# Filler matmuls on the tensor engine ahead of each step's first projection, with a per-step count

A Trainium2 kernel in raw Bass, reviewed for correctness before it was run.

## The reference

~~~python
import jax
import jax.numpy as jnp
from jax import lax
import numpy as np
D_MODEL = 1024
BATCH = 1
SEQ = 256
DEPTH = 2
GRID_W = 64
CTX_LEN = 256
N_EVEN = (DEPTH + 1) // 2
N_ODD = DEPTH // 2
N_MOD = 9
D_FF = 2816
D_POOL = D_MODEL // 4
POOL_WINDOWS = (2, 4, 8, 16)
N_POOL_GROUPS = len(POOL_WINDOWS)
POOL_GROUP_DIM = D_POOL // N_POOL_GROUPS
D_HGRN = D_MODEL - D_POOL
HGRN_HEAD_DIM = 128
N_HGRN_HEADS = D_HGRN // HGRN_HEAD_DIM
HGRN_CHUNK = 64
D_IN_AB = D_POOL + 5 * D_HGRN
D_GMLP = D_MODEL
GMLP_CHUNK = 128
GMLP_GROUP_DIM = 128
N_GMLP_GROUPS = D_GMLP // GMLP_GROUP_DIM
EPS = 1e-6
kernel_name = 'hybrid_pool_hgrn2_gmlp_macaron_dit'
def rms_norm(x, g):
    xf = x.astype(jnp.float32)
    y = xf * lax.rsqrt(jnp.mean(xf * xf, axis=-1, keepdims=True) + EPS)
    return (y * g.astype(jnp.float32)).astype(x.dtype)
def layer_norm(x, g, b):
    xf = x.astype(jnp.float32)
    xc = xf - jnp.mean(xf, axis=-1, keepdims=True)
    y = xc * lax.rsqrt(jnp.mean(xc * xc, axis=-1, keepdims=True) + EPS)
    return (y * g.astype(jnp.float32) + b.astype(jnp.float32)).astype(x.dtype)
def adaln(x, g, mod, s):
    return rms_norm(x, g) * (1 + mod[:, :, 3 * s + 1]) + mod[:, :, 3 * s]
def gate_of(mod, s):
    return mod[:, :, 3 * s + 2]
def swiglu(h, w1, w3, w2):
    return (jax.nn.silu(h @ w1) * (h @ w3)) @ w2
def centred_mean(x, w):
    L = x.shape[-2]
    cs = jnp.cumsum(x.astype(jnp.float32), axis=-2)
    cs = jnp.concatenate([jnp.zeros_like(cs[..., :1, :]), cs], axis=-2)
    t = jnp.arange(L)
    lo = jnp.clip(t - w // 2, 0, L)
    hi = jnp.clip(t - w // 2 + w, 0, L)
    total = jnp.take(cs, hi, axis=-2) - jnp.take(cs, lo, axis=-2)
    count = (hi - lo).astype(jnp.float32)[:, None]
    return (total / count).astype(x.dtype)
def pool_mixer(xa, w_pool, scale, on_grid):
    B, L, _ = xa.shape
    if on_grid:
        rows = L // GRID_W
        xr = xa.reshape(B, rows, GRID_W, D_POOL)
    else:
        xr = xa
    groups = jnp.split(xr, N_POOL_GROUPS, axis=-1)
    y = jnp.stack([centred_mean(g, w) - g for g, w in zip(groups, POOL_WINDOWS)], axis=-2)
    y = jnp.einsum('...gc,gcd->...gd', y, w_pool)
    return y.reshape(B, L, D_POOL) * scale
def split_heads(a):
    B, L, _ = a.shape
    return a.reshape(B, L, N_HGRN_HEADS, HGRN_HEAD_DIM).transpose(0, 2, 1, 3).astype(jnp.float32)
def hgrn_prep(p, lb):
    q, v, f_fwd, f_bwd, g = jnp.split(p, 5, axis=-1)
    q = split_heads(jax.nn.silu(q)) * (HGRN_HEAD_DIM ** -0.5)
    v = split_heads(v)
    dirs = []
    for f, lbd in ((f_fwd, lb[0]), (f_bwd, lb[1])):
        lbh = lbd.astype(jnp.float32).reshape(1, N_HGRN_HEADS, 1, HGRN_HEAD_DIM)
        forget = lbh + (1 - lbh) * jax.nn.sigmoid(split_heads(f))
        dirs.append((1 - forget, jnp.log(forget)))
    return q, v, dirs, g
def hgrn_chunk_scan(q, k, v, logf, s0):
    B, H, L, _ = q.shape
    n = L // HGRN_CHUNK
    def to_chunks(a):
        return jnp.moveaxis(a.reshape(B, H, n, HGRN_CHUNK, a.shape[-1]), 2, 0)
    mask = jnp.tril(jnp.ones((HGRN_CHUNK, HGRN_CHUNK), dtype=bool))[:, :, None]
    def step(S, inp):
        qc, kc, vc, lf = inp
        b = jnp.cumsum(lf, axis=2)
        o_inter = jnp.einsum('bhjk,bhkv->bhjv', qc * jnp.exp(b), S)
        diff = b[:, :, :, None, :] - b[:, :, None, :, :]
        decay = jnp.exp(jnp.where(mask, diff, -jnp.inf))
        a = jnp.einsum('bhjk,bhjik,bhik->bhji', qc, decay, kc)
        o = o_inter + jnp.einsum('bhji,bhiv->bhjv', a, vc)
        b_last = b[:, :, -1:, :]
        S = jnp.exp(b[:, :, -1, :])[..., None] * S + jnp.einsum('bhik,bhiv->bhkv', kc * jnp.exp(b_last - b), vc)
        return S, o
    S, o = lax.scan(step, s0, (to_chunks(q), to_chunks(k), to_chunks(v), to_chunks(logf)))
    o = jnp.moveaxis(o, 0, 2).reshape(B, H, L, v.shape[-1])
    return o, S
def hgrn_readout(o, gate, g_norm, dtype):
    B, H, L, dv = o.shape
    o = o.transpose(0, 2, 1, 3)
    o = o * lax.rsqrt(jnp.mean(o * o, axis=-1, keepdims=True) + EPS)
    o = o.reshape(B, L, D_HGRN) * g_norm.astype(jnp.float32)
    return (o * jax.nn.silu(gate.astype(jnp.float32))).astype(dtype)
def hgrn_mixer(p_lat, p_ctx, lb, g_norm):
    q_l, v_l, dirs_l, gate_l = hgrn_prep(p_lat, lb)
    q_c, v_c, dirs_c, gate_c = hgrn_prep(p_ctx, lb)
    B = p_lat.shape[0]
    s0 = jnp.zeros((B, N_HGRN_HEADS, HGRN_HEAD_DIM, HGRN_HEAD_DIM), jnp.float32)
    o_lat = jnp.zeros_like(v_l)
    o_ctx = jnp.zeros_like(v_c)
    for d, reverse in enumerate((False, True)):
        def flip(a, reverse=reverse):
            return jnp.flip(a, axis=2) if reverse else a
        k_c, lf_c = dirs_c[d]
        k_l, lf_l = dirs_l[d]
        oc, s_ctx = hgrn_chunk_scan(flip(q_c), flip(k_c), flip(v_c), flip(lf_c), s0)
        ol, _ = hgrn_chunk_scan(flip(q_l), flip(k_l), flip(v_l), flip(lf_l), s_ctx)
        o_ctx = o_ctx + flip(oc)
        o_lat = o_lat + flip(ol)
    return (hgrn_readout(o_lat, gate_l, g_norm, p_lat.dtype),
            hgrn_readout(o_ctx, gate_c, g_norm, p_ctx.dtype))
def ab_mixer(h_lat, h_ctx, w_in, w_pool, pool_scale, lb, g_norm, w_out):
    p_lat = h_lat @ w_in
    p_ctx = h_ctx @ w_in
    a_lat = pool_mixer(p_lat[..., :D_POOL], w_pool, pool_scale, True)
    a_ctx = pool_mixer(p_ctx[..., :D_POOL], w_pool, pool_scale, False)
    b_lat, b_ctx = hgrn_mixer(p_lat[..., D_POOL:], p_ctx[..., D_POOL:], lb, g_norm)
    out_lat = jnp.concatenate([a_lat, b_lat], axis=-1) @ w_out
    out_ctx = jnp.concatenate([a_ctx, b_ctx], axis=-1) @ w_out
    return out_lat, out_ctx
def gmlp_mixer(h, w_in, ln_g, ln_b, w_s, b_s, w_out):
    B, L, _ = h.shape
    z = jax.nn.gelu(h @ w_in)
    u, v = jnp.split(z, 2, axis=-1)
    v = layer_norm(v, ln_g, ln_b)
    n = L // GMLP_CHUNK
    vr = v.reshape(B, n, GMLP_CHUNK, N_GMLP_GROUPS, GMLP_GROUP_DIM)
    sv = jnp.einsum('gpq,bnqgc->bnpgc', w_s, vr) + b_s.T[None, None, :, :, None]
    return (u * sv.reshape(B, L, D_GMLP)) @ w_out
def setup_inputs(seed: int = 0) -> dict:
    key = jax.random.key(seed)
    ks = jax.random.split(key, 23)
    D = D_MODEL
    def nrm(k, shape, scale):
        return jax.random.normal(k, shape, jnp.float32) * scale
    return {
        'x': nrm(ks[0], (BATCH, SEQ, D), 1.0),
        'c': nrm(ks[1], (BATCH, D), 1.0),
        'ctx': nrm(ks[2], (BATCH, CTX_LEN, D), 1.0),
        'c_ctx': nrm(ks[3], (D,), 1.0),
        'mod_w': nrm(ks[4], (DEPTH, D, N_MOD * D), 0.5 * D ** -0.5),
        'mod_b': nrm(ks[5], (DEPTH, N_MOD * D), 0.02),
        'norm_g': 1.0 + nrm(ks[6], (DEPTH, 3, D), 0.05),
        'ffn_w1': nrm(ks[7], (DEPTH, 2, D, D_FF), D ** -0.5),
        'ffn_w3': nrm(ks[8], (DEPTH, 2, D, D_FF), D ** -0.5),
        'ffn_w2': nrm(ks[9], (DEPTH, 2, D_FF, D), D_FF ** -0.5),
        'ab_w_in': nrm(ks[10], (N_EVEN, D, D_IN_AB), D ** -0.5),
        'pool_w': nrm(ks[11], (N_EVEN, N_POOL_GROUPS, POOL_GROUP_DIM, POOL_GROUP_DIM), POOL_GROUP_DIM ** -0.5),
        'pool_scale': 1.0 + nrm(ks[12], (N_EVEN, D_POOL), 0.05),
        'hgrn_lb': nrm(ks[13], (N_EVEN + 1, 2, D_HGRN), 1.0),
        'hgrn_norm_g': 1.0 + nrm(ks[14], (N_EVEN, D_HGRN), 0.05),
        'ab_w_out': nrm(ks[15], (N_EVEN, D_POOL + D_HGRN, D), (D_POOL + D_HGRN) ** -0.5),
        'gmlp_w_in': nrm(ks[16], (N_ODD, D, 2 * D_GMLP), D ** -0.5),
        'gmlp_ln_g': 1.0 + nrm(ks[17], (N_ODD, D_GMLP), 0.05),
        'gmlp_ln_b': nrm(ks[18], (N_ODD, D_GMLP), 0.02),
        'gmlp_w_s': nrm(ks[19], (N_ODD, N_GMLP_GROUPS, GMLP_CHUNK, GMLP_CHUNK), GMLP_CHUNK ** -0.5),
        'gmlp_b_s': 1.0 + nrm(ks[20], (N_ODD, N_GMLP_GROUPS, GMLP_CHUNK), 0.05),
        'gmlp_w_out': nrm(ks[21], (N_ODD, D_GMLP, D), D_GMLP ** -0.5),
        'final_g': 1.0 + nrm(ks[22], (D,), 0.05),
    }
def reference(x, c, ctx, c_ctx, mod_w, mod_b, norm_g, ffn_w1, ffn_w3, ffn_w2,
              ab_w_in, pool_w, pool_scale, hgrn_lb, hgrn_norm_g, ab_w_out,
              gmlp_w_in, gmlp_ln_g, gmlp_ln_b, gmlp_w_s, gmlp_b_s, gmlp_w_out, final_g):
    B = x.shape[0]
    lb_all = jnp.cumsum(jax.nn.softmax(hgrn_lb.astype(jnp.float32), axis=0), axis=0)
    xl, xc = x, ctx
    for i in range(DEPTH):
        ctx_live = any(j % 2 == 0 for j in range(i, DEPTH))
        mod_l = (jax.nn.silu(c) @ mod_w[i] + mod_b[i]).reshape(B, 1, N_MOD, D_MODEL)
        mod_c = (jax.nn.silu(c_ctx) @ mod_w[i] + mod_b[i]).reshape(1, 1, N_MOD, D_MODEL)
        xl = xl + 0.5 * gate_of(mod_l, 0) * swiglu(adaln(xl, norm_g[i, 0], mod_l, 0), ffn_w1[i, 0], ffn_w3[i, 0], ffn_w2[i, 0])
        if ctx_live:
            xc = xc + 0.5 * gate_of(mod_c, 0) * swiglu(adaln(xc, norm_g[i, 0], mod_c, 0), ffn_w1[i, 0], ffn_w3[i, 0], ffn_w2[i, 0])
        h_l = adaln(xl, norm_g[i, 1], mod_l, 1)
        if i % 2 == 0:
            e = i // 2
            h_c = adaln(xc, norm_g[i, 1], mod_c, 1)
            o_l, o_c = ab_mixer(h_l, h_c, ab_w_in[e], pool_w[e], pool_scale[e], lb_all[e], hgrn_norm_g[e], ab_w_out[e])
            xc = xc + gate_of(mod_c, 1) * o_c
        else:
            o = i // 2
            o_l = gmlp_mixer(h_l, gmlp_w_in[o], gmlp_ln_g[o], gmlp_ln_b[o], gmlp_w_s[o], gmlp_b_s[o], gmlp_w_out[o])
            if ctx_live:
                h_c = adaln(xc, norm_g[i, 1], mod_c, 1)
                o_c = gmlp_mixer(h_c, gmlp_w_in[o], gmlp_ln_g[o], gmlp_ln_b[o], gmlp_w_s[o], gmlp_b_s[o], gmlp_w_out[o])
                xc = xc + gate_of(mod_c, 1) * o_c
        xl = xl + gate_of(mod_l, 1) * o_l
        xl = xl + 0.5 * gate_of(mod_l, 2) * swiglu(adaln(xl, norm_g[i, 2], mod_l, 2), ffn_w1[i, 1], ffn_w3[i, 1], ffn_w2[i, 1])
        if ctx_live:
            xc = xc + 0.5 * gate_of(mod_c, 2) * swiglu(adaln(xc, norm_g[i, 2], mod_c, 2), ffn_w1[i, 1], ffn_w3[i, 1], ffn_w2[i, 1])
    return rms_norm(xl, final_g)
_drawn_inputs = setup_inputs
def setup_inputs(seed=0):
    import zlib
    import numpy as np
    out = dict(_drawn_inputs(seed))
    spreads = {}
    factors = {'ctx': 7.239,
     'c_ctx': 7.534,
     'pool_scale': 8.0,
     'hgrn_lb': 4.617,
     'hgrn_norm_g': 6.335,
     'gmlp_ln_g': 5.536,
     'gmlp_ln_b': 34.142,
     'gmlp_b_s': 5.619}
    for name, (base, spread) in spreads.items():
        noise = np.random.default_rng([zlib.crc32(name.encode()), seed]).standard_normal(out[name].shape)
        drawn = base * np.exp(spread * noise) if base else spread * noise
        out[name] = jnp.asarray(drawn.astype(out[name].dtype))
    for name, factor in factors.items():
        out[name] = (out[name] * factor).astype(out[name].dtype)
    return out
~~~

## The kernel before

This version passed the check below.

Parts that the change does not touch are left out, as marked.

~~~python
from contextlib import ExitStack
import numpy as np
import concourse.bass as bass
from concourse import mybir
F32 = mybir.dt.float32
F32R = mybir.dt.float32r
U8 = mybir.dt.uint8
ALU = mybir.AluOpType
ACT = mybir.ActivationFunctionType
AX = mybir.AxisListType
P = 128
D = 1024
KC = D // P
LAT = 256
CTX = 256
BOTH = LAT + CTX
FF = 2816
NF = FF // P
NF_FIRST = 12
POOL_TILES = 2
HEADS = 6
DH = 128
GRID_W = 64
PAD = 8
ROWS = LAT // GRID_W
RW = GRID_W + 2 * PAD
N_MOD = 9
GROUPS = 8
EPS = 1e-6
LEVELS = 8
SLOTS = 4
FIRST_PAIRS = KC
C_NORM, C_LB, C_HG, C_PS, C_C, C_CC, N_PAR = 0, 48, 72, 78, 80, 88, 96
# ... lines 34 to 57 left out
STEPS, N_PAIRS = plan()
JOBS = [(0, v, m) for m in (2, 3, 4) for v in (0, 1)] + [(0, 0, m) for m in range(5, 9)] \
    + [(1, 0, m) for m in range(9)]
JOBS_AT = {0: ((6, (0, 1)), (12, (2, 3))), 1: ((8, (6, 7)),), 3: ((8, (10, 11)),), 4: ((12, (14, 15)),), 6: ()}
JOBS_BEFORE = {0: (), 1: (4, 5), 2: (8, 9), 3: (), 4: (12, 13), 5: (16, 17), 6: (18,)}
# ... lines 63 to 66 left out
def _build(nc, t, stack):
    def sb(name, shape, dt=F32, within=stack):
        return within.enter_context(nc.sbuf_tensor(name, shape, dt))
    xT = sb("xT", [P, KC, BOTH])
    xn_hi = sb("xn_hi", [P, KC, BOTH], F32R)
    xn_lo = sb("xn_lo", [P, KC, BOTH], F32R)
    w_raw = sb("w_raw", [P, SLOTS, D])
    w_hi = sb("w_hi", [P, SLOTS, D], F32R)
    w_lo = sb("w_lo", [P, SLOTS, D], F32R)
    m_raw = sb("m_raw", [P, 2, 2, D])
    m_acc = sb("m_acc", [P, 2, D])
# ... lines 78 to 149 left out
    ps = stack.enter_context(nc.psum_tensor("ps", [P, 8, 512], F32))
    sem = {name: stack.enter_context(nc.semaphore(name)) for name in (
# ... lines 152 to 226 left out
    def _(sp):
# ... lines 228 to 231 left out
        sp.dma_start(xin[:, 2:4, :], t["ctx"].rearrange("(n p) d -> p n d", p=P)).then_inc(sem["xin_full"], 16)
        def load(n, slot, src, free=True):
            if free:
                sp.wait_ge(sem["lo_done"], n - (SLOTS - 1))
            dst = w_raw[:, slot, :]
            if len(src.shape) == 3:
# ... lines 238 to 245 left out
        for k in range(KC):
            for m in range(2):
                n = 2 * k + m
                load(n, n % SLOTS, first[k * P:(k + 1) * P, m * D:(m + 1) * D], free=n >= SLOTS)
                if n == SLOTS - 1:
                    sp.dma_start(masks_in[:, :, :], t["masks"]).then_inc(sem["tables"], 16)
                    sp.dma_start(inv_cnt[:, :, :], t["inv_cnt"]).then_inc(sem["tables"], 16)
        for s in STEPS:
            if s.kind == "ffn":
# ... lines 255 to 262 left out
                if s.pEnd == N_PAIRS:
                    sp.wait_ge(sem["tile_used"], 2 * s.pA + SLOTS)
                    sp.dma_start(g_out[:, :], t["final_g"][None, :].to_broadcast((P, D))).then_inc(sem["g_out_in"], 16)
                in_pairs(sp, s.pB, s.nf // 2, down)
            elif s.kind == "ab":
# ... lines 268 to 272 left out
                for i, c in enumerate(tiles):
                    load(2 * s.pA + i, (2 * s.pA + i) % SLOTS, cols(t["ab_w_in"], c))
                    if i == 2 * SLOTS - 1:
                        sp.wait_ge(sem["pool_w"], 1)
                        for g in range(4):
                            r = 64 * (g % 2)
                            sp.dma_start(pw[r:r + 64, g // 2, r:r + 64], t["pool_w"][g]).then_inc(sem["pool_w"], 16)
                for i in range(KC):
                    load(2 * s.pB + i, (2 * s.pB + i) % SLOTS, rows(t["ab_w_out"], i))
            else:
                def columns(l, parity, off=0):
# ... lines 284 to 286 left out
                for l in range(2):
                    columns(l, (s.pA + l) % 2)
                sp.wait_ge(sem["tile_used"], 2 * s.pA + SLOTS)
                sp.dma_start(ws[:, :, :], t["gmlp_w_s"].rearrange("g p q -> p g q")).then_inc(sem["gm_in"], 16)
                for dst, src in ((ln_g, t["gmlp_ln_g"]), (ln_b, t["gmlp_ln_b"]), (bs, t["gmlp_b_s"])):
# ... lines 292 to 302 left out
    def _(pool):
        pool.wait_ge(sem["act_setup"], 1)
        for n in range(SLOTS):
            pool.wait_ge(sem["hi_done"], n + 1)
            nc.gpsimd.tensor_tensor(w_lo[:, n, :], w_raw[:, n, :], w_hi[:, n, :].bitcast(F32), ALU.subtract).then_inc(sem["lo_done"], 1)
        pool.wait_ge(sem["tile_used"], 2 * FIRST_PAIRS + SLOTS)
        pool.sem_inc(sem["pool_held"], 1)
        def load(w, col, kk):
# ... lines 311 to 358 left out
        def split(pair):
            for j in range(2):
                slot = 2 * ((s.pA + pair) % 2) + j
                pool.wait_ge(sem["hi_done"], 2 * (s.pA + pair) + j + 1)
                nc.gpsimd.tensor_tensor(w_lo[:, slot, :], w_raw[:, slot, :], w_hi[:, slot, :].bitcast(F32),
                                        ALU.subtract).then_inc(sem["lo_done"], 1)
        for pair in (1, 2, 3):
# ... lines 366 to 381 left out
    def _(act):
        def split(n, slot):
            act.wait_ge(raw_full[slot], raw_count(n, slot))
            act.wait_ge(sem["tile_used"], n + 1)
            nc.scalar.activation(w_hi[:, slot, :], w_raw[:, slot, :], ACT.Copy).then_inc(sem["hi_done"], 1)
        def split_next(l, p0, parity):
            for j in range(2):
# ... lines 389 to 421 left out
        for l in range(1, FIRST_PAIRS):
            split_next(l, 0, l % 2)
        act.wait_ge(sem["tile_used"], 2 * FIRST_PAIRS + SLOTS)
        nc.scalar.activation(mod_row[:, D:2 * D].rearrange("p (a b) -> p a b", a=2), first_out(1), ACT.Copy).then_inc(sem["row_copied"], 1)
        for si, s in enumerate(STEPS):
            if s.kind == "ffn":
                if not (si == 1):
                    norm(NRM[si], EV_BEFORE[si], s.T, shift_of(mod_cols, s.layer, 6 * s.j, s.T),
                         U0[si])
                def up(l, parity):
                    split_next(l, s.pA, parity)
                    act.wait_ge(sem["tile_used"], (l + s.pA) * 2 + 1 + SLOTS)
                    act.wait_ge(sem["gated"], l + (s.q0 + 1))
                    nc.scalar.activation(act_s[:, parity, tok(s.T)], ps[:, 2 * parity, tok(s.T)],
# ... lines 436 to 445 left out
            elif s.kind == "ab":
                def split_pair(pair):
                    for j in range(2):
                        split(2 * (s.pA + pair) + j, 2 * ((s.pA + pair) % 2) + j)
                norm(NRM[si], EV_BEFORE[si], BOTH, shift_of(mod_cols, 0, 3, BOTH), U0[si], lambda: split_pair(1))
                def bank(pair, j):
                    return ps[:, 2 * ((s.pA + pair) % 2) + j, :]
                def projected(pair, j):
                    act.wait_ge(sem["tile_used"], 2 * (s.pA + pair) + SLOTS + 1 + j)
                def gathers(h, levels):
                    for L in levels:
                        B = 1 << (L - 1)
# ... lines 458 to 461 left out
                        else:
                            act.wait_ge(sem["k_upd"], 7 * h + L - 1)
                        nc.scalar.activation(as3(Kc[:, L, :], B), picked_k(h % 2, B, True), ACT.Copy).then_inc(sem["gathered"], 1)
                        if L == 1:
                            act.wait_ge(sem["q_init"], h + 1)
# ... lines 467 to 530 left out
                for c in range(KC):
                    publish(U0[si] + 16 + c, mix_hi[:, c, :])
                    if c == 3:
                        gate_sigmoid(2, 0)
# ... lines 535 to 540 left out
            else:
                norm(NRM[si], EV_BEFORE[si], LAT, shift_of(mod_cols, 1, 3, LAT), U0[si])
                act.wait_ge(sem["ws_t"], 1)
                nc.scalar.activation(wsT[:, :, :], ps[:, 5:7, :].rearrange("p a (g q) -> p (a g) q", q=P), ACT.Copy).then_inc(sem["wsT_done"], 1)
                def gelu(l, j):
                    act.wait_ge(sem["tile_used"], 2 * (s.pA + l) + (j + 1 + SLOTS))
                    if l < 4:
                        if l:
# ... lines 549 to 567 left out
                for g in range(GROUPS):
                    publish(U0[si] + 8 + g, xn_hi[:, g, 0:LAT])
                    if g in OUT_SPLITS:
                        l = OUT_SPLITS.index(g)
# ... lines 572 to 581 left out
    def _(dve):
# ... lines 583 to 587 left out
        def split(n, slot):
            dve.wait_ge(sem["hi_done"], n + 1)
            nc.vector.tensor_tensor(w_lo[:, slot, :], w_raw[:, slot, :], w_hi[:, slot, :].bitcast(F32),
                                    ALU.subtract).then_inc(sem["lo_done"], 1)
        def split_next(l, p0, parity):
# ... lines 593 to 657 left out
        def evict(ev, T, tiles, gates):
            per_bank = BOTH // T
            for d in range(KC):
                if d == KC - per_bank:
                    dve.wait_ge(sem["tile_used"], tiles + SLOTS)
                elif d % per_bank == 0:
                    dve.wait_ge(sem["y_ready"], Y0[ev] + d // per_bank + 1)
# ... lines 665 to 672 left out
        link(nc.vector.memset(eps[:, :], EPS))
        for s_, n_ in ((sem["tile_used"], SLOTS), (sem["gated"], 2), (sem["mod_red"], 2), (sem["acc_done"], 1)):
            dve.sem_inc(s_, n_)
        dve.wait_ge(sem["turned_in"], 1)
# ... lines 677 to 696 left out
        norm_rstd(0, BOTH, 0)
        dve.wait_ge(sem["lo_done"], SLOTS)
        for l in range(1, FIRST_PAIRS - 1):
            split_next(l, 0, l % 2)
# ... lines 701 to 705 left out
        split(2 * FIRST_PAIRS, 0)
        dve.wait_ge(sem["tile_used"], 2 * FIRST_PAIRS + SLOTS)
        nc.vector.tensor_copy(mod_row[:, 0:D].rearrange("p (a b) -> p a b", a=2), first_out(0)).then_inc(sem["row_copied"], 1)
        split(2 * FIRST_PAIRS + 1, 1)
# ... lines 710 to 718 left out
        for si, s in enumerate(STEPS):
            if s.kind == "ffn":
                m0 = 0 if s.j == 0 else 6
                if si != 1:
                    norm(NRM[si], s.T, shift_of(mod_cols, s.layer, m0 + 1, s.T), shift_of(mod_cols, s.layer, m0, s.T), U0[si])
                take_jobs(JOBS_BEFORE[si])
                def up(l, parity):
                    split_next(l, s.pA, parity)
                    dve.wait_ge(sem["silu_done"], l + (s.q0 + 1))
                    dve.wait_ge(sem["tile_used"], (l + s.pA) * 2 + 2 + SLOTS)
                    dve.wait_ge(sem["lo_done"], (l + s.pA) * 2 + 2)
                    nc.vector.tensor_tensor(hm[:, parity, tok(s.T)], act_s[:, parity, tok(s.T)], ps[:, 2 * parity + 1, tok(s.T)],
# ... lines 731 to 738 left out
            elif s.kind == "ab":
                norm(NRM[si], BOTH, shift_of(mod_cols, 0, 4, BOTH), shift_of(mod_cols, 0, 3, BOTH), U0[si])
                take_jobs(JOBS_BEFORE[si])
                nc.vector.memset(xp[:, :, :], 0.0)
# ... lines 743 to 759 left out
                def updates(h):
# ... lines 761 to 763 left out
                    for L in range(1, LEVELS):
                        B = 1 << (L - 1)
# ... lines 766 to 777 left out
                    dve.wait_ge(sem["k_upd"], 7 * h + 7)
                    k = picked_k(hp, P, False, True)
                    nc.vector.tensor_tensor(k, k, other_k(P, True), ALU.mult).then_inc(sem["k_final"], 1)
                def forget(h, j):
                    hp, c = h % 2, j * HEADS + h
# ... lines 783 to 813 left out
                def scaled_output(h):
# ... lines 815 to 817 left out
                    nc.vector.scalar_tensor_tensor(out=Os[:, h, :], in0=Os[:, h, :], scalar=par[:, C_HG + h:C_HG + h + 1],
                                                   in1=orstd, op0=ALU.mult, op1=ALU.mult).then_inc(sem["o_scaled"], 1)
                dve.wait_ge(sem["tile_used"], 2 * s.pA + SLOTS + 1)
                dve.wait_ge(sem["pool_w"], 1)
                nc.vector.tensor_copy(rows_of(xp, 0), bank(0, 0)[:, 0:LAT].rearrange("p (r c) -> p r c", r=ROWS)).then_inc(sem["pool_in"], 1)
# ... lines 823 to 845 left out
                gate(1, 1)
                u0 = U0[si] + 16
                def mixed(c):
                    slot_read(u0 + c)
# ... lines 850 to 874 left out
            else:
                norm(NRM[si], LAT, [mod_cols(1, 0, 4)], [mod_cols(1, 0, 3)], U0[si])
                take_jobs(JOBS_BEFORE[si])
                def turned(l):
# ... lines 879 to 895 left out
                for l in range(8):
# ... lines 897 to 906 left out
                    if l == 6:
# ... lines 908 to 911 left out
                        normalised(1)
                u0 = U0[si] + 8
                def gated(g):
                    dve.wait_ge(sem["sv_done"], g + 1)
                    slot_read(u0 + g)
                    bias = ap3(bs, D, g * P, (0, 2), (1, P))
                    link(nc.vector.tensor_tensor(sv[:, g % 2, :].rearrange("p (a b) -> p a b", a=2),
                                                 ps[:, g % 4, 0:LAT].rearrange("p (a b) -> p a b", a=2), bias, ALU.add))
                    nc.vector.tensor_tensor(tbuf[:, (u0 + g) % 3, :], sv[:, g % 2, :], Ug[:, g, :], ALU.mult).then_inc(sem["t_done"], 1)
                dve.wait_ge(sem["tile_used"], 2 * s.pB + SLOTS)
                gated(0)
                for g in range(GROUPS):
                    if g + 1 < GROUPS:
                        gated(g + 1)
                    publish(u0 + g, xn_hi[:, g, 0:LAT], xn_lo[:, g, 0:LAT])
                    if g in OUT_SPLITS:
                        l = OUT_SPLITS.index(g)
                        split_next(l, s.pB, (s.pB + l) % 2)
                split_next(3, s.pB, (s.pB + 3) % 2)
                evict(EV[si], LAT, 2 * s.pEnd, [mod_cols(1, 0, 5)])
        dve.wait_ge(sem["g_out_in"], 16)
        for n in range(2):
            dve.wait_ge(sem["out_rms"], n + 1)
            link(nc.vector.reciprocal(stat[:, 2 + n:3 + n], stat[:, n:n + 1]))
            nc.vector.scalar_tensor_tensor(out=yo[:, n, :], in0=out_rows(n), scalar=stat[:, 2 + n:3 + n], in1=g_out[:, :],
                                           op0=ALU.mult, op1=ALU.mult).then_inc(sem["yo_done"], 1)
    @block.tensor
    def _(pe):
        def product(out, st_hi, st_lo, mv_hi, mv_lo, start, stop, shared=False):
            nc.tensor.matmul(out, st_lo, mv_hi, start=start, stop=False, skip_group_check=shared)
            nc.tensor.matmul(out, st_hi, mv_lo, start=False, stop=False, skip_group_check=shared)
            return nc.tensor.matmul(out, st_hi, mv_hi, start=False, stop=stop, skip_group_check=shared)
        def tile_ready(n):
            pe.wait_ge(sem["lo_done"], n + 1)
        def project(n, slot, T):
            tile_ready(n)
            for k in range(KC):
                w = slice(k * P, (k + 1) * P)
                last = product(ps[:, slot, 0:T], w_hi[:, slot, w], w_lo[:, slot, w],
                               xn_hi[:, k, 0:T], xn_lo[:, k, 0:T], k == 0, k == KC - 1)
            last.then_inc(sem["tile_used"], 1)
        def project_first(n0, widths, xn0, per_chunk):
            for i in range(len(widths)):
                tile_ready(n0 + i)
            for k in range(KC):
                pe.wait_ge(sem["xn_done"], xn0 + (k + 1) * per_chunk)
                for i, T in enumerate(widths):
                    slot, w = (n0 + i) % SLOTS, slice(k * P, (k + 1) * P)
                    last = product(ps[:, slot, 0:T], w_hi[:, slot, w], w_lo[:, slot, w],
                                   xn_hi[:, k, 0:T], xn_lo[:, k, 0:T], k == 0, k == KC - 1, shared=True)
                    if k == KC - 1:
                        last.then_inc(sem["tile_used"], 1)
        def down(n, slot, T, hi, lo, start, stop):
            tile_ready(n)
            per_bank = BOTH // T
            for d in range(KC):
                w = slice(d * P, (d + 1) * P)
                last = product(y_at(T, d), w_hi[:, slot, w], w_lo[:, slot, w], hi, lo,
                               start and d % per_bank == 0, stop, shared=True)
                if stop and d % per_bank == per_bank - 1 and d < KC - 1:
                    last.then_inc(sem["y_ready"], 1)
            last.then_inc(sem["tile_used"], 1)
        def norm(nrm, T):
            for d in range(SQ_MMS):
                if d < SQ_MMS - 1:
                    pe.wait_ge(sem["sq_done"], 8 * nrm + d + 1)
                else:
                    pe.wait_ge(sem["sq_sum"], (KC - SQ_MMS) * (nrm + 1))
                nc.tensor.matmul(ps[:, ssq_bank(T), tok(T)], ones[:, :], square_at(d, T),
                                 start=(d == 0), stop=(d == SQ_MMS - 1)).then_inc(sem["sq_used"], 1)
        def take_jobs(jobs):
            if jobs:
                pe.wait_ge(sem["mod_fin"], jobs[0] + 1)
            for j in jobs:
                pe.wait_ge(sem["acc_done"], j + 2)
                for c in range(KC):
                    mm = nc.tensor.matmul(ps[:, 7, (j % 2) * KC + c:(j % 2) * KC + c + 1], m_acc[:, j % 2, c * P:(c + 1) * P], ones[:, 0:1],
                                          start=True, stop=True)
                mm.then_inc(sem["mod_red"], 1)
        pe.wait_ge(sem["consts"], 16)
        pe.wait_ge(sem["params"], 32)
        pe.wait_ge(sem["dve_chain"], 1)
        nc.tensor.transpose(ps[:, 0, 0:N_PAR], par_rows[0:N_PAR, :], ident[0:N_PAR, 0:N_PAR])
        R = N_MOD * KC
        for l in range(2):
            mm = nc.tensor.transpose(ps[:, 0, P + l * P:P + l * P + R], mb_rows[0:R, l, :], ident[0:R, 0:R])
        mm.then_inc(sem["turned_in"], 1)
        pe.wait_ge(sem["xin_full"], 32)
        for k in range(KC):
            if k >= 4:
                pe.wait_ge(sem["x_upd"], k - 3)
            for n in range(4):
                mm = nc.tensor.transpose(ps[:, X_BANKS[k % 4], n * P:(n + 1) * P], xin[:, n, k * P:(k + 1) * P], ident[:, :])
            mm.then_inc(sem["turned_in"], 1)
        norm(0, BOTH)
        pe.wait_ge(sem["silu_split"], 1)
        for k in range(KC):
            for m in range(2):
                n = 2 * k + m
                tile_ready(n)
                for half in range(2):
                    c = slice(half * 512, half * 512 + 512)
                    last = product(first_out(m)[:, half, :], silu_hi[:, 2 * k:2 * k + 2], silu_lo[:, 2 * k:2 * k + 2],
                                   w_hi[:, n % SLOTS, c], w_lo[:, n % SLOTS, c], k == 0, k == KC - 1)
                last.then_inc(sem["tile_used"], 1)
        pe.wait_ge(sem["row_copied"], 2)
        for c in range(2 * KC):
            mm = nc.tensor.transpose(ps[:, 5, 2 * c:2 * c + 2], mod_row[:, c * P:(c + 1) * P], ident[0:2, 0:2])
        mm.then_inc(sem["first_turned"], 1)
        for si, s in enumerate(STEPS):
            if s.kind == "ffn":
                if si > 1:
                    norm(NRM[si], s.T)
                    take_jobs(JOBS_BEFORE[si])
                elif si == 1:
                    pe.wait_ge(sem["x_upd"], 8 * EV[0] + 4)
                    take_jobs(JOBS_BEFORE[si])
                    pe.wait_ge(sem["x_upd"], 8 * EV[0] + 8)
                pe.wait_ge(sem["gated"], s.q0 + 2)
                par0 = s.pA % 2
                if si == 1:
                    for j in range(2):
                        project(2 * s.pA + j, 2 * par0 + j, s.T)
                else:
                    project_first(2 * s.pA, (s.T, s.T), U0[si], s.T // LAT)
                def up(l, parity):
                    pe.wait_ge(sem["gated"], l + (s.q0 + 1))
                    for j in range(2):
                        project((l + s.pA) * 2 + j, 2 * parity + j, s.T)
                with_jobs(pe, si, 1, up, take_jobs)
                pe.wait_ge(sem["mod_fin"], jobs_taken(si) + 1)
                if s.T == BOTH:
                    pe.wait_ge(sem["gated"], s.q0 + s.nf + 2)
                def add(l, parity, start=False, stop=False, skip=0):
                    for j in range(2):
                        f = (l + skip) * 2 + j
                        pe.wait_ge(sem["hlo_done"], f + (s.q0 + 1))
                        down((l + (s.pB + skip)) * 2 + j, 2 * parity + j, s.T, h_at(h_hi, s.T, f), h_at(h_lo, s.T, f),
                             start and j == 0, stop and j == 1)
                n = s.nf // 2
                add(0, s.pB % 2, start=True)
                in_pairs(pe, s.pB + 1, n - 2, lambda l, parity: add(l, parity, skip=1))
                add(n - 1, (s.pB + n - 1) % 2, stop=True)
            elif s.kind == "ab":
                norm(NRM[si], BOTH)
                take_jobs(JOBS_BEFORE[si])
                def banks_free(pair):
                    if pair == 2:
                        pe.wait_ge(sem["pool_in"], 2)
                    elif pair == 15:
                        pe.wait_ge(sem["g_done"], 2)
                    elif pair % 2:
                        pe.wait_ge(sem["sig_done"], pair - 1)
                    elif pair:
                        pe.wait_ge(sem["q_read"], pair // 2 - 1)
                        pe.wait_ge(sem["v_done"], pair // 2 - 1)
                def project_one(pair, j, T):
                    project(2 * (s.pA + pair) + j, 2 * ((s.pA + pair) % 2) + j, T)
                def levels(h, groups):
                    for b in groups:
                        i = 5 * h + b
                        if i >= 2:
# ... lines 1074 to 1077 left out
                        if b < 4:
                            for L in (2 * b, 2 * b + 1):
                                for n in range(2):
                                    at = (L % 2) * 2 * P + n * P
                                    x = slice(n * P, (n + 1) * P)
                                    mm = nc.tensor.matmul(ps[:, 4 + i % 2, at:at + P], Kc[:, L, x], Qc[:, L, x], start=True, stop=True)
                        else:
                            for n in range(2):
                                mm = nc.tensor.matmul(ps[:, 4 + i % 2, n * P:(n + 1) * P], Kc[:, LEVELS, n * P:(n + 1) * P],
                                                      Qc[:, LEVELS, (1 - n) * P:(2 - n) * P], start=True, stop=True)
                        mm.then_inc(sem["lvl_done"], 1)
                def turned_keys(h):
                    pe.wait_ge(sem["k_final"], h + 1)
                    if h >= 1:
                        pe.wait_ge(sem["orms_done"], h)
                    else:
                        pe.wait_ge(sem["mod_fin"], jobs_taken(si) + 1)
                    for d in range(2):
                        for n in range(2):
                            mm = nc.tensor.transpose(ps[:, 7, (2 * d + n) * P:(2 * d + n + 1) * P],
                                                     Kd[:, h % 2, d, LAT + n * P:LAT + (n + 1) * P], ident[:, :])
                    mm.then_inc(sem["kt_done"], 1)
                def states(h):
                    pe.wait_ge(sem["kt_copied"], h + 1)
                    pe.wait_ge(sem["v_done"], h + 1)
                    for d in range(2):
                        for n in range(2):
                            mm = nc.tensor.matmul(ps[:, 7, d * DH:(d + 1) * DH], kT[:, 2 * d + n, :], Vd[:, h % 2, 2 + n, :],
                                                  start=(n == 0), stop=(n == 1))
                    mm.then_inc(sem["s_done"], 1)
                def outputs(h):
                    hp = h % 2
                    pe.wait_ge(sem["s_copied"], h + 1)
                    pe.wait_ge(sem["q_final"], h + 1)
                    pe.wait_ge(sem["cp_done"], 5 * h + 5)
                    if h >= 1:
                        pe.wait_ge(sem["o_copied"], h)
                    else:
                        pe.wait_ge(sem["pooled"], 1)
                    o = ps[:, 6, :]
                    nc.tensor.matmul(o[:, 0:LAT], Sd[:, 0, :], Qd[:, hp, 1, :], start=True, stop=False, skip_group_check=True)
                    nc.tensor.matmul(o[:, 0:LAT], Sd[:, 1, :], Qd[:, hp, 0, :], start=False, stop=False, skip_group_check=True)
                    for n in range(2):
                        x, y = slice(n * P, (n + 1) * P), slice((1 - n) * P, (2 - n) * P)
                        nc.tensor.matmul(o[:, x], Vd[:, hp, n, :], Am[:, n, :], start=False, stop=False, skip_group_check=True)
                        mm = nc.tensor.matmul(o[:, y], Vd[:, hp, n, :], Ax[:, n, :], start=False, stop=(n == 1), skip_group_check=True)
                    mm.then_inc(sem["o_done"], 1)
                def output_squares(h):
                    pe.wait_ge(sem["o_copied"], h + 1)
                    nc.tensor.matmul(ps[:, 7, 0:LAT], ones[:, :], osq, start=True, stop=True).then_inc(sem["oss_done"], 1)
                project_first(2 * s.pA, (LAT, LAT, BOTH), U0[si], 2)
                project_one(1, 1, BOTH)
                for h in range(HEADS):
                    qv = 2 + 2 * h
                    banks_free(qv)
                    project_one(qv, 0, LAT)
                    project_one(qv, 1, BOTH)
                    if h == 0:
                        pe.wait_ge(sem["py_done"], 1)
                        pe.wait_ge(sem["pool_w"], 1 + 64)
                        for c in range(POOL_TILES):
                            mm = nc.tensor.matmul(ps[:, 6, c * LAT:(c + 1) * LAT], pw[:, c, :], py[:, c, :], start=True, stop=True)
                        mm.then_inc(sem["pm_done"], 1)
                    else:
                        outputs(h - 1)
                    pe.wait_ge(sem["v_raw"], h + 1)
                    for n in range(4):
                        mm = nc.tensor.transpose(ps[:, 2 * ((s.pA + qv) % 2) + 1, n * P:(n + 1) * P], hm[:, 1, n * P:(n + 1) * P], ident[:, :])
                    mm.then_inc(sem["vt_done"], 1)
                    T = BOTH if h < HEADS - 1 else LAT
                    banks_free(qv + 1)
                    project_one(qv + 1, 0, T)
                    levels(h, (0, 1))
                    if h >= 1:
                        output_squares(h - 1)
                    project_one(qv + 1, 1, T)
                    levels(h, (2, 3))
                    turned_keys(h)
                    levels(h, (4,))
                    states(h)
                banks_free(14)
                project_one(14, 0, LAT)
                project_one(14, 1, LAT)
                outputs(HEADS - 1)
                banks_free(15)
                project_one(15, 0, LAT)
                output_squares(HEADS - 1)
                project_one(15, 1, LAT)
                pe.wait_ge(sem["orms_done"], HEADS)
                for c in range(KC):
                    pe.wait_ge(sem["xn_done"], U0[si] + 16 + c + 1)
                    down(2 * s.pB + c, (2 * s.pB + c) % SLOTS, LAT, mix_hi[:, c, :], mix_lo[:, c, :], c == 0, c == KC - 1)
            else:
                norm(NRM[si], LAT)
                take_jobs(JOBS_BEFORE[si])
                pe.wait_ge(sem["gm_in"], 64)
                for g in range(GROUPS):
                    mm = nc.tensor.transpose(ps[:, 5 + g // 4, (g % 4) * P:(g % 4 + 1) * P], ws[:, g, :], ident[:, :])
                mm.then_inc(sem["ws_t"], 1)
                def turn(l):
                    for j in range(2):
                        pe.wait_ge(sem["v_gelu"], 2 * l + j + 1)
                        for n in range(2):
                            mm = nc.tensor.transpose(ps[:, 2 * ((s.pA + l) % 2) + j, n * P:(n + 1) * P], hm[:, j, n * P:(n + 1) * P], ident[:, :])
                        mm.then_inc(sem["vt_done"], 1)
                project_first(2 * s.pA, (LAT, LAT), U0[si], 1)
                for l in range(1, 8):
                    for j in range(2):
                        if 2 <= l < 6:
                            pe.wait_ge(sem["v_copied"], 2 * (l - 2) + j + 1)
                        elif l >= 6:
                            pe.wait_ge(sem["u_done"], 2 * (l - 6) + j + 1)
                        project(2 * (s.pA + l) + j, 2 * ((s.pA + l) % 2) + j, LAT)
                    if 1 <= l <= 4:
                        turn(l - 1)
                def spatial(g):
                    if g < 4:
                        pe.wait_ge(sem["u_done"], 8)
                    else:
                        pe.wait_ge(sem["t_done"], U0[si] + 8 + g - 3)
                    for n in range(2):
                        mm = nc.tensor.matmul(ps[:, g % 4, n * P:(n + 1) * P], Vt[:, n, g * P:(g + 1) * P], wsT[:, g, :],
                                              start=True, stop=True)
                    mm.then_inc(sem["sv_done"], 1)
                pe.wait_ge(sem["wsT_done"], 1)
                pe.wait_ge(sem["ln_done"], 2)
                for g in range(4):
                    spatial(g)
                pe.wait_ge(sem["mod_fin"], jobs_taken(si) + 1)
                for c in range(KC):
                    pe.wait_ge(sem["xn_done"], U0[si] + 8 + c + 1)
                    down(2 * s.pB + c, (2 * s.pB + c) % SLOTS, LAT, xn_hi[:, c, 0:LAT], xn_lo[:, c, 0:LAT], c == 0, c == KC - 1)
                    if c < 4:
                        spatial(c + 4)
        for n in range(2):
            for k in range(KC):
                pe.wait_ge(sem["x_upd"], 8 * EV[6] + k + 1)
                mm = nc.tensor.transpose(out_rows(n)[:, k * P:(k + 1) * P], xT[:, k, n * P:(n + 1) * P], ident[:, :])
            mm.then_inc(sem["yt_done"], 1)
EV = {0: 1, 1: 2, 2: 3, 3: 4, 4: 5, 5: 6, 6: 7}
EV_BEFORE = {0: 0, 2: 2, 3: 3, 4: 4, 5: 5, 6: 6}
SQ_MMS = 5
Y0 = {1: 0, 2: 7, 3: 14, 4: 17, 5: 20, 6: 23, 7: 26}
NRM = {0: 0, 2: 1, 3: 2, 4: 3, 5: 4, 6: 5, 7: 6}
U0 = {0: 0, 1: 16, 2: 16, 3: 40, 4: 48, 5: 56, 6: 72}
X_BANKS = (1, 2, 3, 6)
DVE_PARAMS, DVE_LB = 2, 4
FIRST_SPLITS = (1, 3, 5, 6)
OUT_SPLITS = (1, 4, 6)
MIX_SPLITS = (4, 6, 7)
AB = 2
def jobs_taken(si):
    done = [j for i in JOBS_BEFORE if i <= si for j in JOBS_BEFORE[i]]
    done += [j for i in JOBS_AT if i <= si for _, jobs in JOBS_AT[i] for j in jobs]
    return max(done) + 1
def norm_units(T):
    return [(k, c) for k in range(KC) for c in range(T // LAT)]
def shift_of(mod_cols, layer, m, T):
    return [mod_cols(layer, c, m) for c in range(T // LAT)]
def raw_count(n, slot):
    return (n - slot) * (16 // SLOTS) + 16
def rows_of(xp, c):
    return xp[:, c, :].rearrange("p (r w) -> p r w", r=ROWS)[:, :, PAD:PAD + GRID_W]
def pool_windows(nc, dve, link, xp, xs, py, inv_cnt, sem):
    for c in range(POOL_TILES):
        cur, width = xp[:, c, :], 1
        n = ROWS * RW
        windows = ((2, 4), (8, 16))[c]
        for i in range(4):
            nxt = xs[:, i % 2, 0:n - width]
            link(nc.vector.tensor_tensor(nxt, cur[:, 0:n - width], cur[:, width:n], ALU.add))
            n -= width
            width *= 2
            cur = xs[:, i % 2, 0:n]
            if width in windows:
                half = windows.index(width)
                q = slice(64 * half, 64 * half + 64)
                start = PAD - width // 2
                full = bass.AP(xs, (i % 2) * ROWS * RW + start + 64 * half * 2 * ROWS * RW,
                               [[2 * ROWS * RW, 64], [RW, ROWS], [1, GRID_W]])
                cnt = bass.AP(inv_cnt, c * GRID_W + 64 * half * POOL_TILES * GRID_W,
                              [[POOL_TILES * GRID_W, 64], [0, ROWS], [1, GRID_W]])
                out = py[q, c, :].rearrange("p (r w) -> p r w", r=ROWS)
                link(nc.vector.tensor_tensor(out, full, cnt, ALU.mult))
                last = nc.vector.tensor_tensor(out, out, rows_of(xp, c)[q], ALU.subtract)
                link(last)
                if width == windows[1]:
                    break
    nc.vector.tensor_copy(py[:, 0, 0:1], py[:, 0, 0:1]).then_inc(sem["py_done"], 1)
def constants():
# ... lines 1268 to 1270 left out
    for L in range(1, LEVELS):
        B = 1 << (L - 1)
# ... lines 1273 to 1279 left out
def kernel(x, c, ctx, c_ctx, mod_w, mod_b, norm_g, ffn_w1, ffn_w3, ffn_w2, ab_w_in, pool_w, pool_scale,
# ... lines 1281 to 1297 left out
    for name, a in arrays.items():
        t[name] = nc.dram_tensor(f"in_{name}", a.shape, mybir.dt.from_np(a.dtype), kind="ExternalInput").ap()
    t["out"] = nc.dram_tensor("out_y", (LAT, D), F32, kind="ExternalOutput").ap()
# ... lines 1301 to 1304 left out
~~~

## The change

While the tensor engine waits for the normalised activations of a step it sits idle, and its clock can fall back to half rate before the first projection begins. The change issues a tuned number of throwaway matmuls per step in `project_first`, after the first weight tiles are ready and before the first `xn_done` wait. They multiply a weight tile by itself into a corner of PSUM bank 6, and the result is never read. `KEEP_WARM` holds the count for each step that starts through `project_first`.

~~~diff
--- before.py
+++ after.py
@@ -949,11 +949,13 @@
                 w = slice(k * P, (k + 1) * P)
                 last = product(ps[:, slot, 0:T], w_hi[:, slot, w], w_lo[:, slot, w],
                                xn_hi[:, k, 0:T], xn_lo[:, k, 0:T], k == 0, k == KC - 1)
             last.then_inc(sem["tile_used"], 1)
-        def project_first(n0, widths, xn0, per_chunk):
+        def project_first(n0, widths, xn0, per_chunk, si):
             for i in range(len(widths)):
                 tile_ready(n0 + i)
+            for _ in range(KEEP_WARM[si]):
+                nc.tensor.matmul(ps[:, 6, 0:LAT], w_hi[:, n0 % SLOTS, 0:P], w_hi[:, n0 % SLOTS, 0:LAT], start=True, stop=True)
             for k in range(KC):
                 pe.wait_ge(sem["xn_done"], xn0 + (k + 1) * per_chunk)
                 for i, T in enumerate(widths):
                     slot, w = (n0 + i) % SLOTS, slice(k * P, (k + 1) * P)
@@ -1032,9 +1034,9 @@
                 if si == 1:
                     for j in range(2):
                         project(2 * s.pA + j, 2 * par0 + j, s.T)
                 else:
-                    project_first(2 * s.pA, (s.T, s.T), U0[si], s.T // LAT)
+                    project_first(2 * s.pA, (s.T, s.T), U0[si], s.T // LAT, si)
                 def up(l, parity):
                     pe.wait_ge(sem["gated"], l + (s.q0 + 1))
                     for j in range(2):
                         project((l + s.pA) * 2 + j, 2 * parity + j, s.T)
@@ -1124,9 +1126,9 @@
                     mm.then_inc(sem["o_done"], 1)
                 def output_squares(h):
                     pe.wait_ge(sem["o_copied"], h + 1)
                     nc.tensor.matmul(ps[:, 7, 0:LAT], ones[:, :], osq, start=True, stop=True).then_inc(sem["oss_done"], 1)
-                project_first(2 * s.pA, (LAT, LAT, BOTH), U0[si], 2)
+                project_first(2 * s.pA, (LAT, LAT, BOTH), U0[si], 2, si)
                 project_one(1, 1, BOTH)
                 for h in range(HEADS):
                     qv = 2 + 2 * h
                     banks_free(qv)
@@ -1179,9 +1181,9 @@
                         pe.wait_ge(sem["v_gelu"], 2 * l + j + 1)
                         for n in range(2):
                             mm = nc.tensor.transpose(ps[:, 2 * ((s.pA + l) % 2) + j, n * P:(n + 1) * P], hm[:, j, n * P:(n + 1) * P], ident[:, :])
                         mm.then_inc(sem["vt_done"], 1)
-                project_first(2 * s.pA, (LAT, LAT), U0[si], 1)
+                project_first(2 * s.pA, (LAT, LAT), U0[si], 1, si)
                 for l in range(1, 8):
                     for j in range(2):
                         if 2 <= l < 6:
                             pe.wait_ge(sem["v_copied"], 2 * (l - 2) + j + 1)
@@ -1224,8 +1226,9 @@
 DVE_PARAMS, DVE_LB = 2, 4
 FIRST_SPLITS = (1, 3, 5, 6)
 OUT_SPLITS = (1, 4, 6)
 MIX_SPLITS = (4, 6, 7)
+KEEP_WARM = {0: 30, 2: 28, 3: 36, 4: 20, 5: 16, 6: 28}
 AB = 2
 def jobs_taken(si):
     done = [j for i in JOBS_BEFORE if i <= si for j in JOBS_BEFORE[i]]
     done += [j for i in JOBS_AT if i <= si for _, jobs in JOBS_AT[i] for j in jobs]
~~~

## The check

The check is the build for the chip, then a run in the instruction-level simulator with its race detector on. The run must end, and the outputs must be finite and agree with the reference within bounds. The ways it can end:

A. it passes
B. a data race: two accesses to the same memory (SBUF, PSUM or DRAM) that nothing orders, a PSUM bank conflict among them
C. a semaphore race: a wait that different increments can meet, or an increment or clear that is not ordered with a wait and can change what the wait sees
D. deadlock or hang: instructions wait on each other for ever, whether the build finds the cycle, the simulator stops, or the run times out
E. NaN or inf turns up in an output or on the way
F. wrong values: finite, but they differ from the reference by more than the check allows
G. a read of memory that was never written or still holds another tile's data, or an access out of bounds
H. the build refuses the kernel: no space, an operand or instruction that the hardware rules do not allow, or a check of the builder such as low-precision accumulation
I. the chip stops the program with an error

## The review, before the run

The only new instructions are the filler matmuls. They read `w_hi[:, n0 % SLOTS, ...]`, write `ps[:, 6, 0:LAT]` and touch no semaphore. The questions are whether the operands are stable and whether bank 6 is free at each of the six sites.

**Operands.** The fillers follow `tile_ready(n0 + i)`, so `lo_done` covers the slot, and `w_hi` was written before `lo_done`. The slot is reused only after `tile_used`, which PE raises later in the same function. Both operands are F32R, and 128 by 256 columns into fp32 fits one bank. Safe.

**Semaphore counts.** No increment or wait is added, so all totals stand. Safe.

**Table keys.** Step 1 calls `project` directly, so the missing key 1 is never looked up. Keys 0, 2, 3, 4, 5 and 6 match the callers.

**Accumulation groups.** Each filler is `start=True, stop=True`. At that point no visible group is open in bank 6, and later users start their own group. Safe.

**Bank 6, step 0.** `X_BANKS` puts input chunks 3 and 7 there. PE's `norm(0, BOTH)` waits for the squares of every chunk, which come from the evacuated data. The `row_copied` wait covers the first modulation rows. Looks ordered.

**Bank 6, step 2.** The previous eviction is behind the `sq_done` and `sq_sum` waits in `norm`. The pool product and `outputs` write bank 6 later on the same in-order PE. Looks ordered.

**Bank 6, steps 3, 4 and 6.** The previous step's output accumulators probably occupy banks 4 to 7. `norm` waits for squares of all eight evicted chunks before the fillers. The modulation jobs write bank 7. `ssq_bank` is not visible. In the gMLP step it is unlikely to be 5 or 6, since the `ws` transposes overwrite those right after `norm`. Its value for `BOTH` is a smaller doubt.

**Bank 6, step 5 (gMLP).** This is the place that deserves the least trust. Just before `project_first`, PE transposes the eight spatial weights into `ps[:, 5 + g // 4, (g % 4) * P:(g % 4 + 1) * P]`. Groups 4 to 7 therefore land in bank 6, and groups 4 and 5 fill columns 0 to 255. PE then raises `ws_t`.

The reader is ACT: `nc.scalar.activation(wsT[:, :, :], ps[:, 5:7, :]...)`, issued after ACT's own `norm` and `act.wait_ge(sem["ws_t"], 1)`. It signals `wsT_done`. PE's only wait on that is `pe.wait_ge(sem["wsT_done"], 1)`, far below, before `spatial`.

Between `ws_t` and the 16 fillers, PE waits only on `lo_done` for tiles `2 * s.pA` and `2 * s.pA + 1`. By the pattern of the other steps (`split_next(3, s.pB, ...)` at a step's end), that first pair is split at the end of the preceding step. ACT's contribution to it thus precedes its `wsT` copy in ACT's program order. The copy cannot be inferred from that wait. The `xn_done` wait comes after the fillers.

Nothing therefore orders the filler writes of bank 6, columns 0:256, against ACT's read of the same bytes. The old code was safe: `project_first` there writes only slot banks 0 to 3, and the next bank 6 writer, `down`, comes after `wsT_done`.

Timing makes this likely to be more than theoretical. ACT must finish its norm work before the copy, while PE goes straight from the transposes to the fillers. Groups 4 and 5 of `wsT` would probably receive `w_hi.T @ w_hi`. If the two do overlap, the Trainium skill's PSUM page says that a TensorE write and a ScalarE access on one bank and quadrant collide, and that the hardware does not arbitrate.

The race detector should report the unordered write and read before any output comparison. Without it, the spatial mixing of two groups would be wrong but finite. Waiting on `wsT_done` before the step 5 fillers, or using a bank that is free there, would close the gap.

Chances: A 5%, B 84%, C 1%, D 1%, E 1%, F 5%, G 1%, H 2%, I 0%.

Forecast: B

## The result

The version failed with a data race.

~~~text
PsumBankConflict: PSUM bank conflict (core 0): Activation READ(ps) and the earlier PE WRITE(ps) both use PSUM bank 6, partitions 0-31, and nothing orders them: the earlier instruction is PE instruction #6390 and engine Activation is only synchronized with PE instructions through #6374. Two engines may not access one 2048-byte PSUM bank within the same 32-partition quadrant at the same time, reads included and whether or not their bytes overlap (here partitions 0-127 on PE and 0-127 on Activation): the bank is one single-ported RAM per partition and the hardware does not arbitrate. On trn2 the NEFF runs to completion and NRT reports TRAINIUM_NC_ERROR_TYPE_PSUM_COLLISION (NRT_EXEC_COMPLETED_WITH_ERR, code 1004), a colliding read can return corrupted data and a colliding Activation or DVE write is mostly dropped; measured for every pairing of a PE write, an Activation read or write and a DVE read or write in one block, clean across quadrants and across banks. Order the two with a semaphore wait, or put them on different banks. (neuron-cc's scheduler fences such pairs, in a pass concourse does not run; Tile serializes the accesses to each PSUM bank.)
Prior Instruction I-10127 :  PE Matmult out=[dt.float32@ps_set+3072:[[4096, 128], [1, 256]]] in=[dt.float32r@w_hi_set+2048:[[4096, 128], [1, 256]], dt.float32r@w_hi_set+2048:[[4096, 128], [1, 128]]] start_tensor_calc=True stop_tensor_calc=True tile_size=(128, 128) tile_position=(0, 0) 
Current Instruction I-3077 : ACT Activation wait:S[ws_t]>=1 out=[dt.float32@wsT_set:[[1024, 128], [1, 1024]]] in=[dt.float32@ps_set+2560:[[4096, 128], [1, 1024]], 0, 1, 0] func=ActivationFunctionType.Copy  update:S[wsT_done]++1
~~~

## The repair

A later version passed the same check. Against the failing version:

~~~diff
--- before.py
+++ after.py
@@ -948,19 +948,19 @@
             for k in range(KC):
                 w = slice(k * P, (k + 1) * P)
                 last = product(ps[:, slot, 0:T], w_hi[:, slot, w], w_lo[:, slot, w],
                                xn_hi[:, k, 0:T], xn_lo[:, k, 0:T], k == 0, k == KC - 1)
             last.then_inc(sem["tile_used"], 1)
         def project_first(n0, widths, xn0, per_chunk, si):
             for i in range(len(widths)):
                 tile_ready(n0 + i)
             for _ in range(KEEP_WARM[si]):
-                nc.tensor.matmul(ps[:, 6, 0:LAT], w_hi[:, n0 % SLOTS, 0:P], w_hi[:, n0 % SLOTS, 0:LAT], start=True, stop=True)
+                nc.tensor.matmul(ps[:, 3, 0:LAT], w_hi[:, n0 % SLOTS, 0:P], w_hi[:, n0 % SLOTS, 0:LAT], start=True, stop=True)
             for k in range(KC):
                 pe.wait_ge(sem["xn_done"], xn0 + (k + 1) * per_chunk)
                 for i, T in enumerate(widths):
                     slot, w = (n0 + i) % SLOTS, slice(k * P, (k + 1) * P)
                     last = product(ps[:, slot, 0:T], w_hi[:, slot, w], w_lo[:, slot, w],
                                    xn_hi[:, k, 0:T], xn_lo[:, k, 0:T], k == 0, k == KC - 1, shared=True)
                     if k == KC - 1:
                         last.then_inc(sem["tile_used"], 1)
         def down(n, slot, T, hi, lo, start, stop):
~~~

## Why

**The fault.** In the gMLP step, the tensor engine first transposes the spatial weights. `ps[:, 5 + g // 4, (g % 4) * P:(g % 4 + 1) * P]` puts groups 4 to 7 in bank 6, with groups 4 and 5 in columns 0 to 255. The last transpose raises `ws_t`.

ScalarE then copies both banks with `nc.scalar.activation(wsT[:, :, :], ps[:, 5:7, :]...)`. It waits for `ws_t` and raises `wsT_done` at the end.

The change put fillers at the head of `project_first`, before its first `xn_done` wait: `nc.tensor.matmul(ps[:, 6, 0:LAT], ...)`. In this step PE calls `project_first` right after the transposes. The only waits between are those of `tile_ready` on `lo_done`. PE's wait on `wsT_done` stands further down, before `spatial`.

So the fillers may run before, during or after the copy.

**The message.**
- The write is at `ps_set+3072`. A bank holds 512 fp32 columns, so this is bank 6, column 0, 256 columns wide.
- The read starts at `ps_set+2560`, which is bank 5. It is 1024 elements long, so it covers banks 5 and 6.
- The read carries `wait:S[ws_t]>=1`, which belongs to this step only.
- ScalarE is ordered with PE through #6374, and the offending write is #6390. The gap is 16, which equals `KEEP_WARM` for step 5. This fits #6374 being the last transpose and #6390 the last filler, if the numbering counts only the matmuls between them. The message does not state that.

The PE write is the earlier access in the report. In that simulated order the filler had already replaced the transposed weights of groups 4 and 5 when the copy came. The fault is therefore an overwrite of live data as well as a shared bank.

**The repair.** One line changes: the filler output moves from bank 6 to bank 3. Nothing else is in the diff.

Bank 3 lies outside `ps[:, 5:7, :]`, so the fillers and the copy no longer share a bank. Bank 6 again has no writer between the transposes and the `wsT_done` wait.

The new place does not spoil results in this step. The filler operand `w_hi_set+2048` is slot 2, since a slot is 1024 elements. With two widths, `project_first` uses slots 2 and 3 and writes banks 2 and 3. Its product at `k == 0` has `start` set, so the filler values in bank 3 are overwritten by a later instruction of the same engine.

This is a cure, not a silencing: the conflicting access is gone. The later version passed the same check, which runs the fillers in all six steps that have a count.

**Not settled.** The failing run stopped at this report. It does not show whether bank 6 was also unsafe in step 6, or how far the outputs would have been wrong. What orders every earlier reader of bank 3 in each step lies partly in lines left out; there the evidence is the pass.

## On a chip

Yes, when the two overlap: the Trainium skill's PSUM page states that a TensorE write and a ScalarE read in one bank and quadrant collide without arbitration, that the run ends with status 1004, and that the read mostly returns wrong data. Even without overlap, fillers that finish before the copy leave `w_hi` products in place of the transposed weights of groups 4 and 5, which follows from the code. No chip run is shown.

## The review in hindsight

The review was right, and the deciding step was to ask of each call site who still reads bank 6. At the gMLP step it set the transposes into `ps[:, 5 + g // 4, ...]` beside the copy of `ps[:, 5:7, :]`. It then found that the only `wsT_done` wait on PE stands below the fillers. The instruction pair, bank, step and columns all match the tool's report.

It also refused to let the `lo_done` wait stand in for the missing one. That argument rested on the pattern of other steps, and the review said so.

One of its two suggested remedies is weak. A `wsT_done` wait before the fillers would order the accesses, but ScalarE makes that copy after its own `norm`, so PE would probably idle through much of the gap that the fillers are meant to fill; the body of that `norm` is not printed. That variant was not run. The other suggestion, a bank that is free there, is what the repair did.

## What to carry to other kernels

When a shared helper gains a write to a fixed PSUM bank, check that bank at every call site, including the instructions that the caller issues just before the call. A result that nobody reads still overwrites the bytes it lands on, and can still collide with another engine's access to the same bank. Find the wait by which the writing engine learns that the last reader is done, and check that it stands above the new write in that engine's own order. A bank that the same engine is about to overwrite with a fresh accumulation start is a candidate for scratch; check that no accumulation group is open in it, and that other engines' earlier accesses to it are ordered before the scratch write itself, not merely before the later overwrite.
